# A change to a kernel

A Trainium2 kernel in raw Bass. Each change is traced through the code before it is run; then its result is given, and at the end why.

## The inputs

From the reference program:

~~~python
D_MODEL = 1024
BATCH = 1
SEQ = 1024
DEPTH = 1
DEC_BATCH = 8
DEC_SEQ = 1
PAST_LEN = 2048
PAGE_SIZE = 128
H_A = 8
HD_A = 64
D_A = H_A * HD_A
D_LORA_W = 64
D_LORA_A = 64
D_LORA_G = 128
GN_EPS = 64e-5
H_Q = 8
H_KV = 2
G_Q = H_Q // H_KV
HD_B = 64
D_B = H_Q * HD_B
WINDOW = 128
ATTN_BLOCK = 128
N_KEYS = 128
N_EXPERTS = N_KEYS * N_KEYS
PEER_HEADS = 8
PEER_DKEY = 256
PEER_HALF = PEER_DKEY // 2
PEER_TOPK = 16
PEER_BLOCK = 128
OFF_R = 0
OFF_K = OFF_R + D_A
OFF_V = OFF_K + D_A
OFF_WD = OFF_V + D_A
OFF_AD = OFF_WD + D_LORA_W
OFF_GD = OFF_AD + D_LORA_A
SHIFT_W = OFF_GD + D_LORA_G
OFF_Q = SHIFT_W
OFF_KB = OFF_Q + D_B
OFF_VB = OFF_KB + H_KV * HD_B
OFF_GA = OFF_VB + H_KV * HD_B
OFF_GB = OFF_GA + D_MODEL
D_IN = OFF_GB + D_MODEL
N_MOD = 6
LN_EPS = 1e-5
DEEPNORM_ALPHA = (2.0 * DEPTH) ** 0.25
DEEPNORM_BETA = (8.0 * DEPTH) ** -0.25
NEG_INF = -1e30
kernel_name = 'rwkv7_swa_sink_peer_deepnorm_step'
~~~

The reference program's inputs, by name, type and shape:

~~~text
x_prompt: float32 [1, 1024, 1024]
x_sample: float32 [8, 1, 1024]
state_wkv: float32 [1, 8, 8, 64, 64]
state_shift: float32 [1, 8, 1792]
cache_k_win: float32 [1, 8, 128, 2, 64]
cache_v_win: float32 [1, 8, 128, 2, 64]
c_prompt: float32 [1, 1024]
c_sample: float32 [8, 1024]
ln_in_g: float32 [1024]
ln_in_b: float32 [1024]
w_ada: float32 [1, 1024, 6144]
b_ada: float32 [1, 6144]
w_in: float32 [1, 1024, 4608]
mu_shift: float32 [1, 1792]
rwkv_w0: float32 [1, 512]
rwkv_w2: float32 [1, 64, 512]
rwkv_a0: float32 [1, 512]
rwkv_a2: float32 [1, 64, 512]
rwkv_g2: float32 [1, 128, 512]
rwkv_k_k: float32 [1, 512]
rwkv_k_a: float32 [1, 512]
rwkv_r_k: float32 [1, 8, 64]
rwkv_gn_g: float32 [1, 512]
rwkv_gn_b: float32 [1, 512]
attn_sinks: float32 [1, 8]
w_pa: float32 [1, 512, 1024]
w_pb: float32 [1, 512, 1024]
w_o: float32 [1, 1024, 1024]
ln1_g: float32 [1, 1024]
ln1_b: float32 [1, 1024]
peer_wq: float32 [1, 1024, 2048]
peer_sub_keys: float32 [1, 2, 128, 128]
peer_u: float32 [1, 16384, 1024]
peer_v: float32 [1, 16384, 1024]
ln2_g: float32 [1, 1024]
ln2_b: float32 [1, 1024]
~~~

## The kernel

This version passes the check below. Parts that the changes do not touch are left out, as marked.

~~~python
from contextlib import ExitStack
import concourse.bass as bass
from concourse import mybir
F32 = mybir.dt.float32
F32R = mybir.dt.float32r
BF16 = mybir.dt.bfloat16
U32 = mybir.dt.uint32
ALU = mybir.AluOpType
ACT = mybir.ActivationFunctionType
AX_X = mybir.AxisListType.X
P = 128
D = 1024
KD = D // P
# ... lines 14 to 50 left out
SH_M, SC_M, GT_M, SH_F, SC_F, GT_F = (8 * i for i in range(6))
def carry(eng, sem):
    eng.sem_inc(sem, 1)
class Chain:
    def __init__(self, eng, sem):
        self.eng, self.sem, self.base, self.n = eng, sem, 0, 0
    def __call__(self, ins):
        self.n += 1
        ins.then_inc(self.sem, 1)
        self.eng.wait_ge(self.sem, self.base + self.n + 1)
# ... lines 61 to 68 left out
        self.tag, self.at, self.ns, self.before = tag, at, ns, before
# ... lines 70 to 234 left out
        V = self.nc.vector
# ... lines 236 to 330 left out
class Norm:
    def __init__(self, nc, sb, pb, sm, ph, consts, vecs, x, name):
        self.nc, self.consts, self.vecs, self.x, self.name = nc, consts, vecs, x, name
        self.mean = sb(ph, f"mean_{name}", [P, NT, TN])
        self.rstd = sb(ph, f"rstd_{name}", [P, NT, TN])
# ... lines 336 to 338 left out
        (self.mean_summed, self.mean_ready, self.centred, self.squared, self.var_summed, self.std_ready, self.scaled,
         self.chain, self.modulated, self.modulated_samples) = sm(
            ph, *(f"{n}_{name}" for n in ("mean_summed", "mean_ready", "centred", "squared", "var_summed", "std_ready",
# ... lines 342 to 348 left out
    def sum_mean(self, pe, t):
        if t >= 2:
            pe.wait_ge(self.mean_ready, t)
        self.sums(self.mean_ps[t % 2], self.tile(t)).then_inc(self.mean_summed, 1)
# ... lines 353 to 357 left out
    def copy(self, act, t):
        act.wait_ge(self.mean_summed, t + 2)
        self.nc.scalar.activation(self.mean[:, t], self.mean_ps[t % 2][:, 0:TN], ACT.Copy).then_inc(self.mean_ready, 1)
    def square_tile(self, act, t):
        act.wait_ge(self.centred, t + 2)
        self.nc.scalar.activation(self.square[:, t], self.tile(t), ACT.Square).then_inc(self.squared, 1)
    def root(self, act, t):
        act.wait_ge(self.var_summed, t + 2)
        self.nc.scalar.activation(self.rstd[:, t], self.var_ps[t % 2][:, 0:TN], ACT.Sqrt,
                                  bias=col(self.consts, "ln_eps")).then_inc(self.std_ready, 1)
    def centre(self, dve):
        for t in range(NT):
            dve.wait_ge(self.mean_ready, t + 2)
            self.nc.vector.tensor_tensor(self.tile(t), self.tile(t), self.mean[:, t].unsqueeze(1).to_broadcast([P, KD, TN]),
                                         ALU.subtract).then_inc(self.centred, 1)
    def scale_tile(self, dve, link, t):
        V = self.nc.vector
        dve.wait_ge(self.std_ready, t + 2)
        link(V.reciprocal(self.rstd[:, t], self.rstd[:, t]))
        link(V.tensor_tensor(self.tile(t), self.tile(t), self.rstd[:, t].unsqueeze(1).to_broadcast([P, KD, TN]), ALU.mult))
# ... lines 378 to 382 left out
    def modulate_prompt(self, act, mod, ha, hb, sc, sh):
        for t in range(NT):
            act.wait_ge(self.scaled, (t + 1) * KD + 1)
            for at, end in self.PIECES[t]:
                for k in range(KD):
                    dst = ha[:, k, at:end] if end <= PART_B.at else hb[:, k, at - PART_B.at:end - PART_B.at]
                    self.nc.scalar.activation(dst, self.x[:, k, at:end], ACT.Identity, scale=mod[:, sc + k, 0:1],
# ... lines 390 to 392 left out
        V = self.nc.vector
# ... lines 394 to 399 left out
def rwkv_inputs(nc, io, sb, pb, sems, consts, vecs, part, h, ya, ob, kt, kh, bh, vt, sgd, pc, w, w_loaded, x_stored, last, edge, beside,
# ... lines 401 to 425 left out
    with ExitStack() as ph:
        tag = part.tag
        w_small = sb(ph, f"w_small_{tag}", [P, NP, P])
        before = sb(ph, "before", [P, 14, NS]) if part.ns else None
        reset = sb(ph, f"reset_{tag}", [P, t_all])
        raws = sb(ph, f"raw_{tag}", [P, 2, 3, 1 + t_all])
        raw = [[raws[:, s, q] for q in range(3)] for s in range(2)]
# ... lines 433 to 448 left out
        with nc.Block(no_gpsimd_drain=True) as block:
            @block.sync
            def _(sp):
# ... lines 452 to 456 left out
                def store(q):
                    sp.wait_ge(taken, evicted["side", q])
                    sp.dma_start(io["side_saved"][:, side_at + q, part.columns], raw[0][q % 3][:, 1:]).then_inc(side_stored[q % 3], 16)
# ... lines 460 to 533 left out
            def evict(act, S, what, n):
                use = (what, n)
                src = ps[place[use] % 2][:, :, 0:tn]
                if what == "bonus":
                    p = n
                    a, norm, decay = (raw[p % 2][q] for q in range(3))
                    act.wait_ge(scan_ready, p + 1)
                    for dst, arg, sign in ((a[:, 1:], decay[:, 1:], -DECAY), (sz, decay[:, 1:], DECAY), (norm[:, 1:], norm[:, 1:], -DECAY)):
                        S.activation(dst, arg, ACT.Exp, scale=sign).then_inc(exp_ready, 1)
                    return
                act.wait_ge(summed, place[use] + 1)
                if what == "in":
# ... lines 546 to 552 left out
                    S.activation(tiles(raw[p % 2][q][:, 1:]), src, ACT.Copy).then_inc(taken, 1)
# ... lines 554 to 559 left out
                elif what == "side":
# ... lines 561 to 563 left out
                    S.activation(tiles(raw[0][n % 3][:, 1:]), src, ACT.Copy).then_inc(taken, 1)
# ... lines 565 to 568 left out
                elif what == "rate":
                    act.wait_ge(mixed, FIRST + 3 * n + 1)
                    S.activation(tiles(raw[n % 2][0][:, 1:]), src, ACT.Sigmoid, bias=vec(vecs, "a0", n)).then_inc(taken, 1)
                else:
                    act.wait_ge(mixed, FIRST + 3 * n + 2)
                    S.activation(tiles(raw[n % 2][1][:, 1:]), src, ACT.Sqrt).then_inc(taken, 1)
# ... lines 575 to 583 left out
            def _(pool):
                if part.ns:
                    for q in range(3):
                        for s in range(2):
                            nc.gpsimd.memset(raw[s][q][:, 0:1], 0.0).then_inc(edges_ready, 1)
# ... lines 589 to 593 left out
            def _(dve):
                link = Link(dve, chain)
                V = nc.vector
                def mix(src, dst, m):
                    if part.ns:
                        V.tensor_copy(edge[:, m:m + 1], src[:, tp:1 + tp])
                        V.tensor_copy(last[:, m, 1:], src[:, 1 + tp:1 + t_all])
                        V.tensor_tensor(tmp[:, 0:tp], src[:, 0:tp], src[:, 1:1 + tp], ALU.subtract)
                        link(V.tensor_tensor(tmp[:, tp:], before[:, m], src[:, 1 + tp:], ALU.subtract))
                    else:
                        V.tensor_copy(last[:, m, 0:1], src[:, tp:1 + tp])
                        V.tensor_tensor(tmp[:, 0:1], edge[:, m:m + 1], src[:, 1:2], ALU.subtract)
                        link(V.tensor_tensor(tmp[:, 1:tp], src[:, 1:tp], src[:, 2:1 + tp], ALU.subtract))
# ... lines 607 to 614 left out
                for q in range(FIRST):
                    dve.wait_ge(taken, evicted["in", q])
                    mix(raw[1][q], (lora, sgd[:])[q], 12 + q)
                    dve.wait_ge(mixed, q + 1)
                    beside.vector(dve, "in", q)
                for p in range(NP):
                    a, norm, decay = (raw[p % 2][q] for q in range(3))
                    if p:
                        dve.wait_ge(summed, place["bonus", p - 1] + 1)
                    for q, dst in enumerate((ya, kh, vt)):
                        dve.wait_ge(taken, evicted["in", FIRST + 3 * p + q])
                        mix(raw[p % 2][q], dst[:, p], p + 4 * q)
# ... lines 627 to 640 left out
                    link(V.reciprocal(norm[:, 1:], norm[:, 1:]))
                    link(V.tensor_tensor(kt[:, p], kt[:, p], norm[:, 1:], ALU.mult))
                    link(V.tensor_tensor(bh[:, p], kt[:, p], a[:, 1:], ALU.mult))
                    V.tensor_tensor(norm[:, 1:], decay[:, 1:], sz, ALU.subtract).then_inc(scan_ready, 1)
# ... lines 645 to 661 left out
class Side:
# ... lines 663 to 692 left out
    def multiply(self, pe, n, products):
        per = self.part.nt
        for at in products:
            tile, k = at // KD, at % KD
            j, t = tile // per, tile % per
            if t == 0 and k == 0:
                pe.wait_ge(self.loaded[j], n * 16 + 17)
            if k == 0:
                pe.wait_ge(self.taken, n * (2 * per) + (tile + 1))
            mm = self.nc.tensor.matmul(self.ps[:, 0:self.part.tn], self.w[:, j, k], self.h[:, k, self.part.tiles[t]],
                                       start=k == 0, stop=k == KD - 1)
            if k == KD - 1:
                mm.then_inc(self.summed, 1)
# ... lines 706 to 712 left out
def rwkv_scan(nc, io, sb, pb, sm, consts, part, h, ya, kt, kh, bh, vt, pc, state, beside, **_):
    NL = len(LEVELS)
    with ExitStack() as ph:
# ... lines 716 to 766 left out
        def multiply(pe, n, pause):
            if side is not None:
                side.multiply(pe, n, during(pause))
# ... lines 770 to 772 left out
        def steps(step):
            def run(eng):
                step(0, None, 0)
                if part.ns:
                    with eng.Fori(0, NC // 2 - 1) as i:
# ... lines 778 to 787 left out
        with nc.Block(no_gpsimd_drain=True) as block:
            @block.gpsimd
            def _(pool):
                G = nc.gpsimd
                def stage(n, slot):
                    if not is_(n, 0):
                        pool.wait_ge(tok_turned, n + 1)
                    G.tensor_copy(bhc, chunk(bh, n)).then_inc(staged, 1)
                    G.tensor_copy(khc, chunk(kh, n)).then_inc(staged, 1)
                    G.tensor_copy(vtc, chunk(vt, n)).then_inc(staged, 1)
                    if not (is_(n, 0) or is_(n, 1)):
                        pool.wait_ge(out_summed, n)
                    G.tensor_copy(kr[slot][:, :, 0], chunk(kt, n)).then_inc(staged, 1)
                    G.tensor_copy(kr[slot][:, :, 1], chunk(ya, n)).then_inc(staged, 1)
                def step(n, c, slot):
# ... lines 803 to 808 left out
                    if not is_(n, NC - 1):
                        stage(n + 1, 1 - slot)
                    for l in range(NL):
                        beside.pool(pool, "grow", n, l)
                stage(0, 0)
                steps(step)(pool)
            @block.tensor
            def _(pe):
# ... lines 817 to 865 left out
                def step(n, c, slot):
# ... lines 867 to 874 left out
                    multiply(pe, n, 0)
                    for l in range(NL):
# ... lines 877 to 886 left out
                        multiply(pe, n, 1 + 2 * l)
# ... lines 888 to 894 left out
                        multiply(pe, n, 2 + 2 * l)
# ... lines 896 to 898 left out
            def _(act):
                S = nc.scalar
                def step(n, c, slot):
# ... lines 902 to 906 left out
                    if c is not None:
                        act.wait_ge(rhs_summed, c + 2)
                        S.activation(rhs, seq_ps[:, 0], ACT.Copy, scale=-1.0).then_inc(rhs_ready, 1)
# ... lines 910 to 925 left out
            def _(dve):
# ... lines 927 to 941 left out
                def grow(n, slot, l):
# ... lines 943 to 948 left out
                    V.tensor_tensor(part, part, inv_ps[:] if l < NL - 1 else inv_ps[:, 1], ALU.subtract).then_inc(inv_grown, 1)
# ... lines 950 to 993 left out
def rwkv_samples(nc, io, sb, pb, sems, consts, vecs, mod, part, c, ya, ob, kt, kh, bh, vt, sgd, beside, ws=None, x_at=None, **_):
    tag, TPH = part.tag, part.tp
    with ExitStack() as ph:
        if part.ns:
# ... lines 998 to 1001 left out
            square_s, rstd_s = (sb(ph, f"gn_{what}_s", [P, NP, NS]) for what in ("square", "rstd"))
# ... lines 1003 to 1009 left out
        rstd = sb(ph, f"gn_rstd_{tag}", [P, TPH])
# ... lines 1011 to 1016 left out
        (g2_loaded, mean_summed, centred, squared, var_summed, std_ready, inverted, spread_summed, scaled, shifted, gate_summed, gated,
# ... lines 1018 to 1031 left out
        with nc.Block(no_gpsimd_drain=True) as block:
# ... lines 1033 to 1049 left out
            def _(pe):
# ... lines 1051 to 1058 left out
                def mean(p):
                    if p >= 2:
                        pe.wait_ge(centred, p - 1)
                    M(wide[p % 2][:], col(consts, "headmean"), ya[:, p, 0:TPH], start=True, stop=True).then_inc(mean_summed, 1)
                def variance(p):
                    pe.wait_ge(squared, p + 1)
                    if p == 0:
                        pe.wait_ge(centred, NP)
                    M(wide[1][32 * p:32 * p + 32], col(consts, "headmean")[:, 0:P:4], square[:, p], start=True, stop=True)\
                        .then_inc(var_summed, 1)
                def back(p):
                    pe.wait_ge(inverted, 1)
# ... lines 1071 to 1073 left out
                    M(wide[p % 2][:], g2[r, NP], rstd[r], start=True, stop=True).then_inc(spread_summed, 1)
# ... lines 1075 to 1126 left out
            def _(act):
                S = nc.scalar
                beside.scalar(act, "norm")
                for p in range(NP):
                    act.wait_ge(centred, p + 1)
# ... lines 1132 to 1135 left out
                S.activation(rstd[:], wide[1][:], ACT.Sqrt, bias=col(consts, "gn_eps")).then_inc(std_ready, 1)
# ... lines 1137 to 1147 left out
            def _(dve):
# ... lines 1149 to 1158 left out
                for p in range(NP):
                    dve.wait_ge(mean_summed, p + 1)
                    V.tensor_tensor(ya[:, p, 0:TPH], ya[:, p, 0:TPH], wide[p % 2][:], ALU.subtract).then_inc(centred, 1)
                if part.ns:
# ... lines 1163 to 1171 left out
                    V.tensor_tensor(state, state, part1, ALU.subtract).then_inc(grown, 1)
# ... lines 1173 to 1180 left out
                V.reciprocal(rstd[:], rstd[:]).then_inc(inverted, 1)
                def scale(p):
                    y = ya[:, p, 0:TPH]
                    dve.wait_ge(spread_summed, p + 1)
                    V.scalar_tensor_tensor(y, wide[p % 2][:], vec(vecs, "gn_g", p), y, ALU.mult, ALU.mult).then_inc(scaled, 1)
# ... lines 1186 to 1199 left out
                if not part.ns:
                    for p in range(0, NP, 2):
                        scale(p)
                        shift(p)
                        scale(p + 1)
# ... lines 1205 to 1210 left out
                step(V.tensor_tensor(ys, ys, by_head, ALU.subtract), 1)
                scale(0)
                shift(0)
                scale(1)
# ... lines 1215 to 1218 left out
                step(V.reciprocal(rstd_s[:], rstd_s[:]), 2)
# ... lines 1220 to 1224 left out
                scale(2)
                shift(2)
                scale(3)
# ... lines 1228 to 1231 left out
def attention(nc, io, sb, pb, sm, sems, consts, part, ob, early, beside, x_at=None, **_):
    tag, tp, t_all = part.tag, part.tp, part.t
    with ExitStack() as at:
# ... lines 1235 to 1242 left out
        with ExitStack() as ph:
# ... lines 1244 to 1258 left out
            (loaded, padded, v_turned, v_taken, scored, biased, chain, max_ready, exped, p_turned,
             p_taken, o_summed, o_ready, o_turned, o_taken, kv_stored, q_loaded, kv_loaded) = sems(
                ph, *(f"{n}_{tag}" for n in (
                    "att_loaded", "padded", "v_turned", "v_taken", "scored", "biased", "att_chain", "max_ready", "exped", "p_turned",
                    "p_taken", "o_summed", "o_ready", "o_turned", "o_taken", "kv_stored", "att_q_loaded", "att_kv_loaded")))
            rounds = [range(1, 1 + NB)] if part.before is None else [range(4), range(4, 1 + NB)]
            with nc.Block(no_gpsimd_drain=True) as block:
# ... lines 1266 to 1292 left out
                def kv_ready(eng):
                    eng.wait_ge(kv_loaded, 32 if part.before is None else 64)
                def padding(eng):
                    if part.before is None:
                        eng.wait_ge(padded, 2)
# ... lines 1298 to 1307 left out
                def _(pe):
# ... lines 1309 to 1326 left out
                    def values(b):
# ... lines 1328 to 1347 left out
                        mm.then_inc(o_summed, 1)
# ... lines 1349 to 1360 left out
                def _(act):
# ... lines 1362 to 1373 left out
                    def values(b):
                        for half in range(2):
                            act.wait_ge(p_turned, b * 2 + half + 1)
                            if b and half == 0:
                                act.wait_ge(o_summed, b)
# ... lines 1379 to 1389 left out
                def _(dve):
# ... lines 1391 to 1394 left out
                    def bias_and_max(b):
# ... lines 1396 to 1403 left out
                        link(V.tensor_tensor(m[:, 3], sinks[:], m[:, 0], ALU.subtract))
                        link(V.tensor_scalar(m[:, 1], m[:, 0], -1.0, None, ALU.mult))
                        dve.sem_inc(max_ready, 1)
                    def divide(b):
# ... lines 1408 to 1410 left out
                        link(V.reciprocal(m[:, 5], m[:, 4]))
                        beside.vector(dve, "values", b)
                        dve.wait_ge(o_summed, b + 1)
# ... lines 1414 to 1426 left out
def sample_attention(nc, io, sb, pb, sm, consts, q_all, k_new, v_new, kc, vc, rel, loaded, ob, tp):
    with ExitStack() as ph:
# ... lines 1429 to 1450 left out
        with nc.Block() as block:
# ... lines 1452 to 1502 left out
            def _(dve):
# ... lines 1504 to 1522 left out
                step(V.reciprocal(stat[:, 5:6], stat[:, 4:5]))
# ... lines 1524 to 1529 left out
def merge_stage(nc, io, sb, pb, sems, ph, part, ya, ob, mh, ml, early, x, x_back, beside):
# ... lines 1531 to 1537 left out
    w_free, summed, gates_ready, parts_ready, joined, high, low, x_scaled = sems(
        ph, *(f"{n}_{tag}" for n in (
            "wm_free", "merge_summed", "gates_ready", "merge_parts", "merge_joined", "merged_high", "merged_low", "x_scaled")))
    with nc.Block(no_gpsimd_drain=True) as block:
# ... lines 1542 to 1570 left out
        def _(act):
            S = nc.scalar
            beside.scalar(act, "merge", -1)
            for n, (m, t) in enumerate(ORDER):
                if t == 0:
# ... lines 1576 to 1579 left out
                    if m >= 1:
                        S.activation(x[:, m - 1], x[:, m - 1], ACT.Copy, scale=ALPHA).then_inc(x_scaled, 1)
                act.wait_ge(joined, n + 1)
                S.activation(mh[:, m, part.tiles[t]], whole[:, n % 2], ACT.Copy).then_inc(high, 1)
                beside.scalar(act, "merge", n)
            S.activation(x[:, KD - 1], x[:, KD - 1], ACT.Copy, scale=ALPHA).then_inc(x_scaled, 1)
        @block.vector
        def _(dve):
            V = nc.vector
            def split(n):
                m, t = ORDER[n]
                dve.wait_ge(high, n + 1)
                V.tensor_tensor(ml[:, m, part.tiles[t]], whole[:, n % 2], mh[:, m, part.tiles[t]].bitcast(F32), ALU.subtract)\
                    .then_inc(low, 1)
            beside.vector(dve, "merge", -1)
            for n, (m, t) in enumerate(ORDER):
# ... lines 1596 to 1598 left out
                if n >= 2:
                    dve.wait_ge(low, n - 1)
# ... lines 1601 to 1606 left out
                V.tensor_tensor(whole[:, n % 2], half[:, n % 2, 0], half[:, n % 2, 1], ALU.add).then_inc(joined, 1)
# ... lines 1608 to 1611 left out
TS = TSP + NS
SAMPLES = TSP // P
class Link:
    def __init__(self, eng, sem):
        self.eng, self.sem, self.n = eng, sem, 0
    def __call__(self, ins):
        self.n += 1
        ins.then_inc(self.sem, 1)
        self.eng.wait_ge(self.sem, self.n)
class Output:
    def __init__(self, nc, io, sb, pb, sems, ph, consts, vecs, mod, part, x, mh, ml, hf, raw, o_loaded, at=None):
        self.nc, self.io, self.consts, self.vecs, self.mod, self.part = nc, io, consts, vecs, mod, part
        self.x, self.mh, self.ml, self.hf, self.raw, self.o_loaded = x, mh, ml, hf, raw, o_loaded
        tag, nt = part.tag, part.nt
        if at is None:
            self.high, self.low = (sb(ph, f"wo_{n}_{tag}", [P, 2, KD, P], F32R) for n in ("high", "low"))
        else:
            self.high, self.low = (nc.alloc_sbuf_tensor_at(f"wo_{n}_{tag}", [P, 2, KD, P], F32R, offset=at + q * 8 * KD * P)
                                   for q, n in enumerate(("high", "low")))
        self.rstd = sb(ph, f"rstd_1_{tag}", [P, 2, part.t // 2])
        self.size = part.t // 2
        self.extra = sb(ph, f"sample_part_{tag}", [P, KD, NS])
        self.ps = [pb(ph, f"wo_ps{s}_{tag}", [P, 2, 512]) for s in range(2)]
        self.mean_ps = pb(ph, f"mean_ps_1_{tag}", [P, 512])
        self.var_ps = pb(ph, f"var_ps_1_{tag}", [P, 512])
        (self.o_high, self.o_low, self.o_summed, self.joined, self.extra_ready, self.extra_added, self.mean_summed, self.centred,
         self.squared, self.var_summed, self.rooted, self.inverted, self.multiplied, self.scaled, self.modulated, self.x_stored) = sems(
            ph, *(f"{n}_{tag}" for n in (
                "wo_high", "wo_low", "wo_summed", "tail_joined", "extra_ready", "extra_added", "mean_summed_1", "centred_1", "squared_1",
                "var_summed_1", "rooted_1", "inverted_1", "multiplied_1", "scaled_1", "modulated_1", "x_stored_1")))
    def tile(self, j):
        return self.x[:, :, j * self.size:(j + 1) * self.size]
    def square(self, j):
        return self.hf[:, :, j * self.size:(j + 1) * self.size]
    def load(self, sp, n):
        if n >= 2:
            sp.wait_ge(self.o_low, n - 1)
        sp.dma_start(self.raw[:, n % 2], self.io["w_o"][n % KD]).then_inc(self.o_loaded[n % 2], 16)
    def split_high(self, act, n):
        act.wait_ge(self.o_loaded[n % 2], 16 * (n // 2 + 1))
        if n >= 2:
            act.wait_ge(self.o_summed, n - 1)
        self.nc.scalar.activation(self.high[:, n % 2], self.raw[:, n % 2], ACT.Copy).then_inc(self.o_high, 1)
    def split_low(self, eng, on, n):
        eng.wait_ge(self.o_high, n + 1)
        on.tensor_tensor(self.low[:, n % 2], self.raw[:, n % 2], self.high[:, n % 2].bitcast(F32), ALU.subtract).then_inc(self.o_low, 1)
    def slot(self, n):
        return self.ps[n // 2 % 2][:, n % 2, 0:self.size]
    def project(self, pe, n):
        pe.wait_ge(self.o_low, n + 1)
        if n >= 4:
            pe.wait_ge(self.joined, n - 3)
        at = n // KD * self.size
        for k in range(KD):
            for q, (w, v) in enumerate(((self.high, self.mh), (self.high, self.ml), (self.low, self.mh))):
                mm = self.nc.tensor.matmul(self.slot(n), w[:, n % 2, k], v[:, k, at:at + self.size],
                                           start=k == 0 and q == 0, stop=k == KD - 1 and q == 2)
        mm.then_inc(self.o_summed, 1)
    def join(self, dve, n):
        V, x, part = self.nc.vector, self.x, self.part
        j, m = divmod(n, KD)
        src = self.slot(n)
        dve.wait_ge(self.o_summed, n + 1)
        size = self.size
        if part.ns and j:
            size -= part.ns
            V.tensor_tensor(self.extra[:, m], src[:, size:], self.mod[:, GT_M + m, 1:], ALU.mult).then_inc(self.extra_ready, 1)
            dve.wait_ge(self.extra_ready, m + 1)
# ... lines 1680 to 1685 stand in the diff
            pe.wait_ge(self.extra_added, KD)
        if j:
            pe.wait_ge(self.centred, j)
        for k in range(KD):
            mm = self.nc.tensor.matmul(self.mean_ps[:, 0:self.size], col(self.consts, "mean"), self.tile(j)[:, k], start=k == 0, stop=k == KD - 1)
        mm.then_inc(self.mean_summed, 1)
    def centre(self, dve, j):
        dve.wait_ge(self.mean_summed, j + 1)
        self.nc.vector.tensor_tensor(self.tile(j), self.tile(j), self.mean_ps[:, 0:self.size].unsqueeze(1).to_broadcast([P, KD, self.size]),
                                     ALU.subtract).then_inc(self.centred, 1)
    def square_tile(self, act, j):
        act.wait_ge(self.centred, j + 1)
        self.nc.scalar.activation(self.square(j), self.tile(j), ACT.Square).then_inc(self.squared, 1)
    def variance(self, pe, j):
        pe.wait_ge(self.squared, j + 1)
        if j:
            pe.wait_ge(self.rooted, j)
        for k in range(KD):
            mm = self.nc.tensor.matmul(self.var_ps[:, 0:self.size], col(self.consts, "mean"), self.square(j)[:, k], start=k == 0, stop=k == KD - 1)
        mm.then_inc(self.var_summed, 1)
    def root(self, act, j):
# ... lines 1707 to 1718 stand in the diff
            V.tensor_scalar(xk, xk, vec(self.vecs, "ln_1_g", k), vec(self.vecs, "ln_1_b", k), ALU.mult, ALU.add).then_inc(self.scaled, 1)
    def modulate(self, act, j):
        at = j * self.size
        end = min(at + self.size, self.part.tp)
        for k in range(KD):
            act.wait_ge(self.scaled, j * KD + k + 1)
            self.nc.scalar.activation(self.hf[:, k, at:end], self.x[:, k, at:end], ACT.Identity,
                                      scale=self.mod[:, SC_F + k, 0:1], bias=self.mod[:, SH_F + k, 0:1]).then_inc(self.modulated, 1)
# ... lines 1727 to 1730 left out
def output_and_queries(nc, io, sb, pb, sems, consts, vecs, mod, ha, x_at, ya, ob, mix_at, early, keys, qt, keys_loaded, q_loaded, beside, **_):
# ... lines 1732 to 1735 left out
    with ExitStack() as ph:
        x = nc.alloc_sbuf_tensor_at("x_a", [P, KD, TS], F32, offset=x_at)
        raw, rows = (nc.alloc_sbuf_tensor_at(n, [P, 2, KD, P], F32, offset=x_at + 4 * KD * TS + q * 8 * KD * P)
# ... lines 1739 to 1746 left out
        wh, wl = (nc.alloc_sbuf_tensor_at(f"wq_{n}", [P, 2, KD, P], F32R, offset=mix_at + q * 8 * KD * P) for q, n in enumerate(("high", "low")))
# ... lines 1748 to 1758 left out
        with nc.Block() as block:
            @block.sync
            def _(sp):
                def load(n):
                    if n >= 2:
                        sp.wait_ge(w_low, n - 1)
                    sp.dma_start(raw[:, n % 2], io["peer_wq"][n]).then_inc(w_loaded[n % 2], 16)
# ... lines 1766 to 1796 left out
            def _(pe):
# ... lines 1798 to 1828 left out
                pe.wait_ge(o.joined, 2 * KD)
# ... lines 1830 to 1840 left out
            def _(act):
                S = nc.scalar
                def high(n):
# ... lines 1844 to 1846 left out
                    S.activation(wh[:, n % 2], raw[:, n % 2], ACT.Copy).then_inc(w_high, 1)
# ... lines 1848 to 1866 left out
                high(0)
                high(1)
# ... lines 1869 to 1872 left out
                for n in range(COUNT):
                    if n + 2 < COUNT:
                        high(n + 2)
                    act.wait_ge(q_summed, n + 1)
                    if n >= 2:
                        act.wait_ge(q_stored[n % 2], 16 * (n // 2))
                    S.activation(out[:, n % 2].rearrange("p (t n) -> p t n", t=2), o.ps[n % 2][:, :, 0:QT], ACT.Copy).then_inc(q_taken, 1)
                    if 2 <= n <= SAMPLES + 2:
# ... lines 1881 to 1887 stand in the diff
                    nc.gpsimd.tensor_tensor(wl[:, n % 2], raw[:, n % 2], wh[:, n % 2].bitcast(F32), ALU.subtract)\
                        .then_inc(w_low, 1)
            @block.vector
            def _(dve):
                V = nc.vector
                def low(j):
                    dve.wait_ge(s_high, j + 1)
                    V.tensor_tensor(sl[:, :, part.tiles[j]], hf[:, :, part.tiles[j]], sh[:, :, part.tiles[j]].bitcast(F32), ALU.subtract)\
# ... lines 1896 to 1905 stand in the diff
                dve.wait_ge(o.scaled, 2 * KD)
                V.tensor_tensor(scratch[:], x[:, :, TSP:], mod[:, SC_F:SC_F + KD, 1:], ALU.mult).then_inc(samples_scaled, 1)
                dve.wait_ge(samples_scaled, 1)
                dve.wait_ge(o.var_summed, 2)
                V.tensor_tensor(hf[:, :, TSP:], scratch[:], mod[:, SH_F:SH_F + KD, 1:], ALU.add).then_inc(samples_ready, 1)
                low(1)
def preload(nc, io, part, x, x_back, raw, loaded):
    nc.sync.dma_start(x[:], io["x_saved"][:, :, part.columns]).then_inc(x_back, 16)
    for n in range(2):
        nc.sync.dma_start(raw[:, n], io["w_o"][n]).then_inc(loaded[n], 16)
def output_dense(nc, io, sb, pb, sems, consts, vecs, mod, ya, ob, mix_at, early, dh, dl, hf, beside, **_):
    part = PART_B
    HALF = KD // 2
    with ExitStack() as ph:
# ... lines 1920 to 1928 left out
        ALL = 2 * KD
        size = o.size
        with nc.Block(no_gpsimd_drain=True) as block:
            @block.sync
            def _(sp):
                o.load(sp, 2)
                beside.sync(sp, "output", -1)
                for n in range(ALL - 1):
                    if n + 3 < ALL:
                        o.load(sp, n + 3)
                    beside.sync(sp, "output", n)
# ... lines 1940 to 1943 left out
            def _(pe):
                beside.tensor(pe, "output", -1)
                for n in range(ALL):
                    o.project(pe, n)
                    if n + 1 < ALL:
                        beside.tensor(pe, "output", n)
# ... lines 1950 to 1956 left out
            def _(act):
# ... lines 1958 to 1964 left out
                beside.scalar(act, "output", -1)
                for n in range(ALL - 1):
                    if n + 2 < ALL:
                        o.split_high(act, n + 2)
                    beside.scalar(act, "output", n)
# ... lines 1970 to 1975 left out
                o.root(act, 1)
                split(1)
            @block.gpsimd
            def _(pool):
                for n in range(2):
# ... lines 1981 to 1987 stand in the diff
            def _(dve):
                def low(j):
                    at = slice(j * size, (j + 1) * size)
                    dve.wait_ge(d_high, j + 1)
                    nc.vector.tensor_tensor(dl[:, :, at], hf[:, :, at], dh[:, :, at].bitcast(F32), ALU.subtract).then_inc(d_low, 1)
                beside.vector(dve, "output", -1)
                for n in range(ALL):
# ... lines 1995 to 2004 stand in the diff
                low(1)
                dve.wait_ge(d_low, 2)
RU, RV = 4, 8
GRP = 4
NSTEP = 4
# ... lines 2010 to 2042 left out
        V = self.nc.vector
# ... lines 2044 to 2086 left out
        V = self.nc.vector
# ... lines 2088 to 2180 left out
NGRP = P // GRP
# ... lines 2182 to 2211 left out
class Feed:
    LATENCY, DOT = 5.0, 1.32
    def __init__(self, interval):
# ... lines 2215 to 2219 left out
        self.stage = {}
# ... lines 2221 to 2303 left out
    def dots(self, now, out):
        if self.du < self.nu and self.u_at[self.du] <= now:
# ... lines 2306 to 2312 left out
            if self.du in [P * (q + 1) for q in range(SAMPLES)] or self.du == self.total_u:
# ... lines 2314 to 2318 left out
                self.stage[i] = ("turn", now + 5.0)
            return self.DOT
        return 0.0
    def weights(self, now, out, turn=True):
        cost = self.flush(now, out)
        for i, (what, at) in list(self.stage.items()):
            if at <= now and ("weigh", i) not in [e for _, _, e in self.later]:
                if i == SAMPLES:
                    self.weighted[i] = now
                    self.stage.pop(i)
                elif turn and self.gv * GRP >= i * P:
                    out.append(("turn_weights", i))
                    self.weighted[i] = now + 3.0
                    self.stage.pop(i)
        return cost
    def groups(self, now, out):
        cost = 0.0
        while self.gv * GRP + GRP <= self.nv:
            i = self.u_tile(self.gv * GRP)
            if self.v_at[self.gv * GRP + GRP - 1] > now or self.weighted.get(i, 1e9) > now:
# ... lines 2339 to 2348 left out
def cuts():
# ... lines 2350 to 2354 left out
        out += [(("grow", n, 0), 6.7 if n else 22.0, 1.5), (("grow", n, 1), 3.0, 2.4), (("grow", n, 2), 0.8, 2.4),
                (("grow", n, 3), 0.8, 2.4), (("grow", n, 4), 0.5, 1.7)]
    out += [(("norm",), 20.0, 2.0), (("attend",), 27.0, 12.0)]
    for b in range(NB):
        out += [(("values", b), 5.9 if b else 13.5, 7.0 if b + 1 < NB else 12.0)]
        out += [(("turned", b), 0.8, 6.0 if b + 2 < NB else 0.0)]
# ... lines 2361 to 2367 stand in the diff
    now = 0.0
    first = [("rows", 0), ("rows", 1), ("scores", 0, 0), ("scores", 0, 1), ("scores", 0, 2), ("scores", 0, 3)]
    for cut, gap, room in cuts():
        out = beats[cut] = first
        first = []
# ... lines 2373 to 2409 left out
def plan_up(feed):
# ... lines 2411 to 2415 left out
    def pieces(now):
        nonlocal pe, piece
        low = 0.0
        while pe <= now and piece < BEATS * PIECES:
# ... lines 2420 to 2424 left out
            if q == 2 and b + 2 < BEATS:
                out.append(("low_u", b + 2))
                low += LOW
# ... lines 2428 to 2432 left out
        return low
# ... lines 2434 to 2454 left out
class Start:
    def __init__(self, nc, sb, sems, ph):
        self.raw = sb(ph, "u_raw", [P, 2, KD, P])
# ... lines 2458 to 2482 left out
class Select:
# ... lines 2484 to 2612 left out
    def steps(self, kind):
        V = self.nc.vector
# ... lines 2615 to 2692 left out
        self.link(V.tensor_tensor(hp[:, 2:4], hp[:, 2:4], hp[:, 0:2], ALU.subtract))
# ... lines 2694 to 2707 left out
        self.link(V.tensor_tensor(self.slot[0:n, 2], self.top[0:n], self.top[0:n, :, 0:1].to_broadcast([n, NH, TOPK]), ALU.subtract))
        self.dve.sem_inc(self.exp_in, 1)
        yield
    def finish(self, kind):
        V = self.nc.vector
# ... lines 2713 to 2715 left out
        self.link(V.reciprocal(self.total[0:n, 1], self.total[0:n, 0]))
# ... lines 2717 to 2731 left out
        V = self.nc.vector
# ... lines 2733 to 2740 left out
def peer_up(nc, io, sb, pb, sems, consts, dh, dl, sparse, feed, ahead, start, select, **_):
    order = plan_up(feed)
    select.count(order)
    with ExitStack() as ph:
        raw = start.raw
# ... lines 2746 to 2760 left out
        with nc.Block(no_gpsimd_drain=True) as block:
            @block.sync
            def _(sp):
                for b in range(2):
                    sp.dma_start(raw[:, b], io["peer_wq"][b]).then_inc(u_loaded[b], 16)
# ... lines 2766 to 2775 left out
                for e in order:
                    if e[0] == "load_u":
# ... lines 2778 to 2781 left out
                        sp.dma_start(raw[:, b % 2], src).then_inc(u_loaded[b % 2], 16)
# ... lines 2783 to 2844 left out
            def _(act):
                S = nc.scalar
                for e in order:
                    if e[0] == "split_u":
# ... lines 2849 to 2852 left out
                        S.activation(uh[:, b % RING], raw[:, b % 2], ACT.Copy).then_inc(u_high, 1)
# ... lines 2854 to 2866 left out
                    elif e[0] == "gates":
                        g = e[1]
                        act.wait_ge(first_even, g + 1)
                        for t in range(GRP):
                            at = g % NGRP * GRP + t
                            S.activation(first[:, g % 2, t], first[:, g % 2, t], ACT.Copy,
                                         scale=slots[:, g // NGRP % 2, 2, at:at + 1]).then_inc(first_ready, 1)
# ... lines 2874 to 2884 left out
            def _(dve):
                V = nc.vector
                sparse.clear(dve)
                for e in order:
# ... lines 2889 to 2904 left out
                    elif e[0] == "low_u":
# ... lines 2906 to 2909 left out
                        V.tensor_tensor(ul[:, b % RING], raw[:, b % 2], uh[:, b % RING].bitcast(F32), ALU.subtract)\
# ... lines 2911 to 2917 left out
TL = 256
# ... lines 2919 to 2921 left out
def plan_down(feed):
# ... lines 2923 to 2930 left out
    def ends(turn):
        nonlocal folded
        while folded <= SAMPLES and feed.step >= (folded * NSTEP + NSTEP if folded < SAMPLES else SAMPLES * NSTEP + 1):
# ... lines 2934 to 2937 left out
            if folded > SAMPLES:
                later.append((now + 16.0, ("load_dense",)))
                at = now + 18.0
                for group in ((0, 1), (2,)):
                    for stage in range(5):
                        for t in group:
                            later.append((at, ("end", t, stage)))
# ... lines 2945 to 2981 left out
    for stage in range(5):
        out += [("end", t, stage) for t in (3, 4)]
    return out
def peer_down(nc, io, sb, pb, sems, consts, vecs, mod, dh, dl, sparse, feed, ahead, start, select, keys_at, **_):
# ... lines 2986 to 2990 left out
    with ExitStack() as ph:
# ... lines 2992 to 3000 left out
        rows = start.raw
        part = nc.alloc_sbuf_tensor_at("ff_part", [P, KD // 2, P], F32, offset=select.at + Select.FREE)
        rstd = sparse.xt[:, 0:2 * TL].rearrange("p (s n) -> p s n", s=2)
# ... lines 3004 to 3008 left out
        (v_high, v_low, weighted, w_high, w_low, summed, taken, cleared, kept, last_summed,
         xs_loaded, xd_loaded, r0, r1, ff_turned, ff_scaled, ff_added, dense_scaled, joined, ln_mean, ln_centred, ln_squared, ln_var,
         ln_root, ln_inverted, ln_multiplied, ln_scaled, ln_scaled_act, y_stored) = sems(
            ph, "v_high", "v_low", "weighted",
            "w_high", "w_low", "turn_summed", "turn_taken", "acc_cleared", "pair_summed", "last_summed",
            "xs_loaded", "xd_loaded", "rows0_loaded", "rows1_loaded", "ff_turned", "ff_scaled", "ff_added", "dense_scaled", "joined",
# ... lines 3015 to 3025 left out
        with nc.Block(no_gpsimd_drain=True) as block:
# ... lines 3027 to 3075 left out
            def _(act):
                S = nc.scalar
                for e in order:
# ... lines 3079 to 3098 left out
                    elif e[0] == "alpha":
                        act.wait_ge(xd_loaded, 16)
                        for m in BLOCKS:
                            S.activation(xd[:, m], xd[:, m], ACT.Copy, scale=ALPHA).then_inc(dense_scaled, 1)
# ... lines 3103 to 3109 left out
                    elif e[0] == "end" and e[2] == 3:
# ... lines 3111 to 3114 left out
                        S.activation(rstd[:, t % 2, 0:ENDS[t][2]], end_ps(t, 1), ACT.Sqrt, bias=col(consts, "ln_eps")).then_inc(ln_root, 1)
                    elif e[0] == "end" and e[2] == 4:
                        t = e[1]
                        act.wait_ge(ln_multiplied, t + 1)
                        for k in range(ON_DVE, KD):
                            xk = end_tile(t)[:, k]
                            S.activation(xk, xk, ACT.Identity, scale=vec(vecs, "ln_2_g", k), bias=vec(vecs, "ln_2_b", k))\
                                .then_inc(ln_scaled_act, 1)
            @block.tensor
            def _(pe):
                for e in order:
# ... lines 3126 to 3157 left out
                    elif e[0] == "end" and e[2] in (0, 3):
                        t = e[1]
                        if e[2] == 0:
# ... lines 3161 to 3163 left out
                            else:
                                pe.wait_ge(joined, KD)
# ... lines 3166 to 3181 left out
            def _(dve):
# ... lines 3183 to 3186 left out
                for e in order:
# ... lines 3188 to 3198 left out
                    elif e[0] == "low_v":
# ... lines 3200 to 3204 left out
                        V.tensor_tensor(vl[:, s, r], v_raw[:, c % 2], vh[:, s, r].bitcast(F32), ALU.subtract)\
                            .then_inc(v_low, 1)
                    elif e[0] == "low_w":
# ... lines 3208 to 3210 left out
                        V.tensor_tensor(wl[:, s, r], prod[:, c % 2], wh[:, s, r].bitcast(F32), ALU.subtract)\
# ... lines 3212 to 3240 left out
                    elif e[0] == "join":
# ... lines 3242 to 3252 left out
                        V.scalar_tensor_tensor(xd[:, m], src, mod[:, GT_F + m, 0:1], xd[:, m], ALU.mult, ALU.add).then_inc(joined, 1)
                    elif e[0] == "end" and e[2] == 1:
# ... lines 3255 to 3257 left out
                        V.tensor_tensor(end_tile(t), end_tile(t), end_ps(t, 0).unsqueeze(1).to_broadcast([P, KD, n]), ALU.subtract)\
                            .then_inc(ln_centred, 1)
                    elif e[0] == "end" and e[2] == 4:
                        t = e[1]
                        n = ENDS[t][2]
                        r = rstd[:, t % 2, 0:n]
                        dve.wait_ge(ln_root, t + 1)
                        V.reciprocal(r, r).then_inc(ln_inverted, 1)
# ... lines 3266 to 3402 left out
~~~

## The check

Each version is built for the chip and then run in the instruction-level simulator with its race detector on. The run must end, and the outputs must be finite and agree with the reference within bounds. A version can fail by a data race, a semaphore race, a deadlock, NaN or inf, wrong values, a read of memory that it has not written, or a refusal by the build. The simulator fills memory that was never written with NaN and refuses most reads of bytes that still belong to an earlier tile.

## Change 1, to the kernel above

~~~diff
--- before.py
+++ after.py
@@ -1680,6 +1680,13 @@
             V.tensor_tensor(x[:, m, part.tp:], x[:, m, part.tp:], self.extra[:, m], ALU.add).then_inc(self.extra_added, 1)
         xt = self.tile(j)[:, m, 0:size]
         V.scalar_tensor_tensor(xt, src[:, 0:size], self.mod[:, GT_M + m, 0:1], xt, ALU.mult, ALU.add).then_inc(self.joined, 1)
+    def second_pass(self, dve, n):
+        V = self.nc.vector
+        if KD <= n + 2 < 2 * KD:
+            self.split_low(dve, V, n + 2)
+        stage = {KD + 1: self.centre, KD + 4: self.invert, KD + 5: self.multiply, KD + 6: self.affine}.get(n)
+        if stage:
+            stage(dve, 0)
     def mean(self, pe, j):
         pe.wait_ge(self.joined, (j + 1) * KD)
         if self.part.ns and j:
@@ -1707,12 +1714,20 @@
         act.wait_ge(self.var_summed, j + 1)
         self.nc.scalar.activation(self.rstd[:, j], self.var_ps[:, 0:self.size], ACT.Sqrt, bias=col(self.consts, "ln_eps")).then_inc(self.rooted, 1)
     def scale(self, dve, j):
+        self.invert(dve, j)
+        self.multiply(dve, j)
+        self.affine(dve, j)
+    def invert(self, dve, j):
+        r = self.rstd[:, j]
+        dve.wait_ge(self.rooted, j + 1)
+        self.nc.vector.reciprocal(r, r).then_inc(self.inverted, 1)
+    def multiply(self, dve, j):
         V = self.nc.vector
         r = self.rstd[:, j]
-        dve.wait_ge(self.rooted, j + 1)
-        V.reciprocal(r, r).then_inc(self.inverted, 1)
         dve.wait_ge(self.inverted, j + 1)
         V.tensor_tensor(self.tile(j), self.tile(j), r.unsqueeze(1).to_broadcast([P, KD, self.size]), ALU.mult).then_inc(self.multiplied, 1)
+    def affine(self, dve, j):
+        V = self.nc.vector
         dve.wait_ge(self.multiplied, j + 1)
         for k in range(KD):
             xk = self.tile(j)[:, k]
@@ -1881,7 +1896,7 @@
                         turned_rows(n - 2)
             @block.gpsimd
             def _(pool):
-                for n in range(2 * KD):
+                for n in range(KD):
                     o.split_low(pool, nc.gpsimd, n)
                 for n in range(COUNT):
                     pool.wait_ge(w_high, n + 1)
@@ -1896,10 +1911,7 @@
                         .then_inc(s_low, 1)
                 for n in range(2 * KD):
                     o.join(dve, n)
-                    if n == KD + 1:
-                        o.centre(dve, 0)
-                    elif n == KD + 4:
-                        o.scale(dve, 0)
+                    o.second_pass(dve, n)
                 o.centre(dve, 1)
                 low(0)
                 o.scale(dve, 1)
@@ -1981,7 +1993,7 @@
                     o.split_low(pool, nc.gpsimd, n)
                 beside.pool(pool, "output", -1)
                 for n in range(ALL - 1):
-                    if n + 2 < ALL:
+                    if n + 2 < KD:
                         o.split_low(pool, nc.gpsimd, n + 2)
                     beside.pool(pool, "output", n)
             @block.vector
@@ -1995,10 +2007,7 @@
                     o.join(dve, n)
                     if n + 1 < ALL:
                         beside.vector(dve, "output", n)
-                    if n == KD + 1:
-                        o.centre(dve, 0)
-                    elif n == KD + 4:
-                        o.scale(dve, 0)
+                    o.second_pass(dve, n)
                 o.centre(dve, 1)
                 low(0)
                 o.scale(dve, 1)
@@ -2361,7 +2370,7 @@
     out += [(("merge", -1), 6.0, 6.0)]
     out += [(("merge", n), 2.6, 4.2) for n in range(KD)]
     out += [(("output", -1), 5.0, 6.0)]
-    out += [(("output", n), 0.5 if n not in (KD + 2, KD + 5) else 3.5, 2.2 if n <= KD else 1.5) for n in range(2 * KD - 1)]
+    out += [(("output", n), 0.6 if n < KD else 2.8, 2.2 if n + 2 < KD else 0.0) for n in range(2 * KD - 1)]
     return out
 def plan_beside(feed):
     beats = {}
~~~

### Trace

**Step 1. The hunks in order.**
- `Output.second_pass` is new. For n = 6..13 it calls `split_low(dve, V, n + 2)`, touching `low`, `raw`, `high`, `o_high` and `o_low`. It also dispatches `centre` at 9, `invert` at 12, `multiply` at 13 and `affine` at 14, all for tile 0.
- `scale` is split into `invert`, `multiply` and `affine`. It touches `rstd`, `rooted`, `inverted`, `multiplied` and `scaled`.
- `output_and_queries`, pool: `split_low` now runs for n = 0..7 instead of 0..15.
- `output_and_queries`, vector: `second_pass(dve, n)` replaces the two stage calls.
- `output_dense`, pool: the guard `n + 2 < ALL` becomes `n + 2 < KD`.
- `output_dense`, vector: `second_pass` comes after `join` and `beside.vector`.
- `cuts`: gap and room numbers for the output beats.

**Step 2. Are all sixteen low halves still produced, once each?** In `output_and_queries` the pool issues 0..7. In `output_dense` it issues 0, 1, then n + 2 = 2..7 for n = 0..5. On the vector side, n = 6 gives 8, n = 7 gives 9, and n = 13 gives 15. At n = 14, n + 2 = 16 fails `< 2 * KD`. So 8 + 8 = 16 increments of `o_low` occur, and `project(15)` with `o_low >= 16` can be met.

**Step 3. Is the new operand form legal on the vector engine?** The call is `on.tensor_tensor(self.low[:, n % 2], self.raw[:, n % 2], self.high[:, n % 2].bitcast(F32), ALU.subtract)`. All operands are full 128-partition SBUF tensors, so both inputs start in quadrant 0 and no cross-quadrant hazard arises. The same form on the vector engine appears in `merge_stage`. The form is legal.

**Step 4. Can the vector engine block for ever at n = 6?** `join(6)` needs `o_summed >= 7`. Then `split_low(8)` waits `o_high >= 9`. `split_high(8)` needs `o_loaded[0] >= 80` and `o_summed >= 7`. `load(8)` needs `o_low >= 7`, which pool items 0..6 give. Nothing there waits on `joined` 8 or later. At n = 13, `split_low(15)` waits `o_high >= 16`, whose `split_high(15)` needs `o_summed >= 14`, already reached by `project(13)`. The PE's `project(n)` wait on `joined >= n - 3` lies behind the vector engine's position. The visible waits make no cycle.

**Step 5. Does `centre(0)` coming after `split_low(11)` at n = 9 close a cycle?** It would if the scalar engine placed `square_tile(act, 0)` before `split_high(11)`. The placement is in left-out lines (1848 to 1866 and 1970 to 1975), so this is not decided by the print. Likewise `invert(0)` at n = 12 follows `split_low(14)` and needs `rooted >= 1`, with the placement of `root(0)` unseen.

**Step 6. Split scale chain.** `invert` increments `inverted` to 1. `multiply` waits `inverted >= j + 1` = 1 and increments `multiplied`; `affine` waits `multiplied >= 1`. Each same-engine read after write has its semaphore. `scale(dve, 1)` comes later and calls all three with j = 1, so the counts stay in order. Tile 0 columns are not touched by `join(13)` and `join(14)`, which write tile 1 columns. This part holds.

**Step 7. Who can meet `o_low >= 8`?** Increments now come from two engines: pool for items 0..7, vector for items 8..15. The question is whether pool item 7 is finished before vector item 8 increments.
Pool item 7 waits `o_high >= 8`, then reads `raw[:, 1]` and `high[:, 1]` and writes `low[:, 1]`.
Vector item 8 is preceded by `o_summed >= 7`, meaning `project(6)` is done, which itself waited `o_low >= 7` (items 0..6). It then waits `o_high >= 9`. `split_high(8)` follows `split_high(7)` on the scalar queue but waits only for its load and `o_summed >= 7`. `load(8)` waits `o_low >= 7`, again items 0..6. None of these waits includes the completion of pool item 7.
So with `o_low` at 7, both pool item 7 and vector item 8 may be in flight, and either may bring it to 8.

**Step 8. What depends on that value?** `project(7)` does `pe.wait_ge(self.o_low, n + 1)`, that is 8, and then reads `low[:, 1]`, which only pool item 7 writes. If vector item 8 supplies the eighth count, the matmuls read `low[:, 1]` as item 5 left it, or half written. `load(9)` waits `o_low >= 8` as well and overwrites `raw[:, 1]`, which pool item 7 may still be reading. The engines are independent queues joined only by semaphores, as the Trainium skill's architecture overview says, so queue position on one proves nothing about the other.

**Step 9. Is the ambiguity resolved elsewhere?** In `output_and_queries`, `second_pass` follows `join` directly, and the pool's printed loop is a bare run of `split_low`; no vector wait names pool item 7. In `output_dense`, `beside.vector(dve, "output", 6)` might wait for pool work issued after item 7, but those bodies are left out. The first function suffices. By the next trip the order is restored: `join(7)` waits `o_summed >= 8`, and `project(8)` waits `o_low >= 9`, which requires both items 7 and 8. Only the handover value 8 is ambiguous, once in each function.

**Step 10. Slot reuse on the later items.** Vector item 9 overwrites `low[:, 1]` after `o_high >= 10`, whose `split_high(9)` needs `o_summed >= 8`, so `project(7)` has finished reading. That protects the reader, but its sequence still starts from the ambiguous wait. Items 10 to 15 stay on one engine and count cleanly.

**Step 11. The cut numbers.** Room for output beats becomes 2.2 for n ≤ 5 and 0.0 after. This only moves planned work; whether every piece still finds a beat depends on left-out lines of `plan_beside`.

**Step 12. Weighing.** The firmest fault is the shared `o_low`: two unordered engines can meet the wait for 8 in `project(7)` and `load(9)`. It is independent of the timing realised, so a semaphore check should report it. The data race on `low[:, 1]` and `raw[:, 1]` is its consequence and ranks behind it. A deadlock through the unseen `square_tile` placement is possible but unsupported. The forecast is a semaphore race.

Verdict before the run: it fails with a semaphore race (chance of passing: 7 in 100).

### Result

The version failed with a semaphore race.

~~~text
SemaphoreRace: DVE (I-6698) increments semaphore 110:wo_low_a from 8 to 9 and is not ordered after SP (I-4987)'s wait for it >= 8, which can be met by Pool (I-6648) (incremented it to 8) and also by this update: on hardware the wait may pass after either.
~~~

## Trying a fix

Steps 7 and 8 found this. The SP wait for 8 on `wo_low_a` is that of `load(9)`; Pool's eighth increment is item 7, and the DVE's 8 to 9 is item 8. Item 8 must follow all eight Pool increments; `second_pass` serves both functions, so one wait there suffices.

~~~diff
--- before.py
+++ after.py
@@ -1683,4 +1683,6 @@
     def second_pass(self, dve, n):
         V = self.nc.vector
+        if n + 2 == KD:
+            dve.wait_ge(self.o_low, KD)
         if KD <= n + 2 < 2 * KD:
             self.split_low(dve, V, n + 2)
~~~

With `o_low` at 8 before the vector engine issues item 8, only Pool can meet the waits for 8, and later increments come from one engine. Pool item 7 needs `split_high(7)` and hence only `o_summed >= 6`, so the new wait closes no visible cycle. The remaining risks are left-out scalar placements of `square_tile`, `root` and `modulate` against `split_high`, and the moved beats in `plan_beside`, which the race could have hidden. A pass is the likelier outcome. Chance of passing: 79 in 100.

The patched version passed the check.

The pass confirms that the added wait orders item 8 after Pool's items 0 to 7 and closes no cycle here; the patched version was not run on a chip. It cures the fault and gives up the overlap of Pool item 7 with vector item 8. Item 8 would also be safe if it were ordered after the waits for 8 in `load(9)` and `project(7)`. "hence only `o_summed >= 6`" omits `o_loaded[1] >= 64`. The risks in left-out lines were guesses.

## Why change 1 failed

For a wait for at least a count, an uncounted increment is safe when ordered after the wait, or after the increments that the wait counted; here neither held. Before the change Pool alone raised `o_low`, on one in-order queue. The fault could also show on a chip, though the version was not run on one: the Trainium skill's architecture overview calls the engines independent, so `raw[:, 1]` could be overwritten while Pool reads it, and `project(7)` could read an old `low[:, 1]`.

The trace in hindsight. The forecast was right. Steps 7 and 8 decided it.

Step 9 is false where it says "requires both items 7 and 8". Item 9 needs only `join(7)` and `o_high >= 10`, both reachable through the ambiguous 8. Items 0 to 6, 8 and 9 then make 9 without item 7, so "Only the handover value 8 is ambiguous" is false too. Step 10's "count cleanly" fails likewise: while Pool item 7 is outstanding, each of items 10 to 15 can supply a count that should have needed only the items before it. The one wait at the handover closes these later counts as well, because every vector item then follows Pool item 7.

Steps 5 and 11 rested on left-out lines. The patched version keeps those placements and cut numbers and passes, so neither fails the check.

To carry over. When part of a loop's producers moves to a second engine under the same counting semaphore, check at the handover that the first engine's last increment is ordered before the second engine's first, or that each increment of the second engine is ordered after the waits that should not count it. If neither holds, follow the off-by-one count into the later waits as well.
